# A change to a kernel

A Trainium2 kernel in raw Bass for eight cores. Each change is traced through the code before it is run; then its result is given, and at the end why.

## The inputs

From the reference program:

~~~python
D_MODEL = 1024
BATCH = 4
SEQ = 4096
DEPTH = 1
N_MEM = 256
CONV_WIDTH = D_MODEL
CONV_K = 3
POOL_WINDOWS = (2, 4, 8, 16)
POOL_GROUPS = len(POOL_WINDOWS)
POOL_WIDTH = D_MODEL
POOL_GROUP_DIM = POOL_WIDTH // POOL_GROUPS
X_HEADS = 4
X_HEAD_DIM = D_MODEL // X_HEADS
X_WIDTH = X_HEADS * X_HEAD_DIM
N_BRANCH = 3
D_FF = ((8 * D_MODEL // 3 + 255) // 256) * 256
EPS = 1e-6
IN_SPLITS = (CONV_WIDTH, CONV_WIDTH, CONV_WIDTH, POOL_WIDTH, X_WIDTH, D_MODEL, D_MODEL, D_MODEL)
D_IN = sum(IN_SPLITS)
kernel_name = "hybrid_gated_conv_pool_memxattn_block"
def setup_inputs(seed: int = 0) -> dict:
    key = jax.random.key(seed)
    ks = jax.random.split(key, 20)
    f32 = jnp.float32
    L = DEPTH
    def nrm(k, shape, fan_in):
        return jax.random.normal(k, shape, f32) * (fan_in ** -0.5)
    def gain(k, shape):
        return 1.0 + 0.05 * jax.random.normal(k, shape, f32)
    return {
        "x": jax.random.normal(ks[0], (BATCH, SEQ, D_MODEL), f32),
        "mem": jax.random.normal(ks[1], (BATCH, N_MEM, D_MODEL), f32),
        "norm_mix": gain(ks[2], (L, D_MODEL)),
        "w_in": nrm(ks[3], (L, D_MODEL, D_IN), D_MODEL),
        "conv_w": nrm(ks[4], (L, CONV_K, CONV_WIDTH), CONV_K),
        "w_conv_out": nrm(ks[5], (L, CONV_WIDTH, D_MODEL), CONV_WIDTH),
        "w_pool": nrm(ks[6], (L, POOL_GROUPS, POOL_GROUP_DIM, POOL_GROUP_DIM), POOL_GROUP_DIM),
        "pool_scale": gain(ks[7], (L, POOL_WIDTH)),
        "norm_mem": gain(ks[8], (L, D_MODEL)),
        "w_kv": nrm(ks[9], (L, D_MODEL, 2 * X_WIDTH), D_MODEL),
        "w_xattn_out": nrm(ks[10], (L, X_WIDTH, D_MODEL), X_WIDTH),
        "w_out": nrm(ks[11], (L, D_MODEL, D_MODEL), D_MODEL),
        "norm_ffn": gain(ks[12], (L, D_MODEL)),
        "w_gate": nrm(ks[13], (L, D_MODEL, D_FF), D_MODEL),
        "w_up": nrm(ks[14], (L, D_MODEL, D_FF), D_MODEL),
        "w_down": nrm(ks[15], (L, D_FF, D_MODEL), D_FF),
        "norm_final": gain(ks[16], (D_MODEL,)),
    }
~~~

## The kernel

This version passes the check below. Parts that the changes do not touch are left out, as marked.

~~~python
import numpy as np
import concourse.bass as bass
import concourse.mybir as mybir
from concourse.bass_utils import run_bass_kernel_spmd
F32 = mybir.dt.float32
BF16 = mybir.dt.bfloat16
AF = mybir.ActivationFunctionType
ALU = mybir.AluOpType
AX = mybir.AxisListType
P = 128
D = 1024
KC = 8
TM = 1024
HALO = 20
TH = TM + HALO
B3 = TH // 3
TOK0 = 32
HC = TOK0 + TM
NT = TM // P
DIN = 8192
DFF = 2816
NF = DFF // P
NMEM = 256
SW = 2048
RING = 12
EPS = 1e-6
# ... lines 27 to 33 stand in the diff
class Steps:
    def __init__(self, nc, known):
        self.nc, self.known = nc, known
        self.handles, self.count, self.over = {}, {}, {}
    def handle(self, sem):
        if sem not in self.handles:
            self.handles[sem] = self.nc.alloc_semaphore(sem)
        return self.handles[sem]
    def done(self, sem, *steps, by=1):
        self.count[sem] = self.count.get(sem, 0) + by
        for s in steps:
            assert s not in self.over, s
            self.over[s] = (sem, self.count[sem])
        return self.handle(sem), by
    def dma(self, sem, *steps):
        return self.done(sem, *steps, by=16)
    def at(self, *step):
        sem, value = self.known["over"][step] if self.known else ("counting", 1)
        return self.handle(sem), value
class Engine:
    def __init__(self, engine):
        self.engine, self.passed = engine, {}
    def wait_ge(self, sem, value):
        if self.passed.get(sem.name, 0) < value:
            self.passed[sem.name] = value
            self.engine.wait_ge(sem, value)
class Banks:
    def __init__(self):
        self.next, self.base, self.old, self.holder = 0, {}, {}, {}
    def turn(self, n):
        b = self.next
        while b + n > 8:
            b = 0
        self.next = (b + n) % 8
        return b
    def take(self, product, n):
        return self.put(product, self.turn(n), n)
    def put(self, product, b, n):
        self.base[product] = b
        self.old[product] = {self.holder[b + i] for i in range(n) if b + i in self.holder}
        self.holder.update((b + i, product) for i in range(n))
        return b
def ring_places():
    place, before, holder = {}, {}, {}
    turn, kept = 0, set()
    def new(*names):
        nonlocal turn
        for name in names:
            while turn % RING in kept:
                turn += 1
            s = turn % RING
            turn += 1
            place[name], before[name] = s, holder.get(s)
            holder[s] = name
# ... lines 88 to 102 left out
    new(*[("wo", 0, q) for q in range(4)])
    for g in range(4):
        conv(1, g)
    for g in range(4):
        new(("in", 1, G_X, g), ("PC", 1, g), ("in", 1, G_A, g), ("in", 1, G_P, g), ("co", 1, g), ("VO", 1, g))
        if g == 0:
            new(*[("xs", n) for n in XS])
            kept.update(place[("xs", n)] for n in XS)
# ... lines 111 to 117 stand in the diff
    users += [("pt", 0, i) for i in range(NT)] + [("h", 1, i) for i in range(NT)]
    users += [("c", 0, i) for i in range(NT)] + [("pt", 1, i) for i in range(NT)]
    return users + [("c", 1, t) for t in CO]
def tmp_tiles():
    order = [("y", 0, 0), ("x1", 0), ("x1", 4)]
    for i in range(NT):
        if 1 <= i <= 3:
# ... lines 125 to 132 stand in the diff
STAT.update({("b", i): 11 + i for i in range(NT)})
STAT.update({("o", i): 19 + i for i in range(NT)})
STAT.update({("x1", i): 27 + i for i in range(NT)})
STAT.update({("y", hf, i): 35 + hf * NT + i for hf in range(2) for i in range(NT)})
HB_USERS = hb_users()
HB_TURN = {user: n for n, user in enumerate(HB_USERS)}
TMP_OF = tmp_tiles()
PLACE, BEFORE = ring_places()
ROLES = ((0, 1, 5, 4, 6), (0, 5, 1, 4, 6))
def emit(nc, known):
    steps = Steps(nc, known)
    done, dma, at = steps.done, steps.dma, steps.at
    banks = Banks()
# ... lines 146 to 170 left out
    HA = sb("hA", (P, KC, HC), BF16)
    AR = sb("arena", (P, 44 * 1024), BF16)
    T = [sb("tmp%d" % i, (P, TH), F32) for i in range(7)]
    gBs = [sb("gB%d" % i, (P, D), F32) for i in range(2)]
    hb = [sb("hb%d" % i, (P, D), BF16) for i in range(4)]
# ... lines 176 to 179 left out
    stat = sb("stat", (P, 3 * NST), F32)
# ... lines 181 to 184 left out
    PS = nc.alloc_psum_tensor("ps", [P, 4096], F32)
# ... lines 186 to 190 left out
    actT = atoms(0, NF).rearrange("p (k t) -> p k t", k=NF)
    wdT = atoms(NF, NF).rearrange("p (k t) -> p k t", k=NF)
# ... lines 193 to 195 left out
    wx = [kT[:, :, :].rearrange("p k t -> p (k t)"), vT[:, :, :].rearrange("p k t -> p (k t)")]
# ... lines 197 to 202 left out
    def bank(b, n=1):
        return PS[:, b * 512:(b + n) * 512]
    def of(product, n=2):
        return bank(banks.base[product], n)
    def quarter(product, q):
        return PS[:, banks.base[product] * 512 + q * 256:banks.base[product] * 512 + (q + 1) * 256]
    def part(product, n):
        return PS[:, banks.base[product] * 512:banks.base[product] * 512 + n]
    def thirds(product):
        return of(product, 3).rearrange("p (n c) -> p n c", n=3)[:, :, 0:B3]
    def rg(slot, a, b):
        return ring[:, PLACE[slot], a:b]
# ... lines 215 to 226 left out
    def st(norm, which, n=1, rows=P):
        c = which * NST + STAT[norm]
        return stat[:rows, c:c + n]
# ... lines 230 to 243 left out
    def projected(product, hf):
        return thirds(product) if hf == 0 else of(product)
    def pool_tiles(w):
        out, src, k = [], 4, 1
        while k < w:
            dst = 5 if src in (4, 6) else 6
# ... lines 250 to 255 stand in the diff
        return (("in", 1, G_X, g), ("PC", 1, g)) if q == "X" else (("in", 1, G_A, g), ("in", 1, G_P, g))
    def pair_sum(q, n):
        k = ("T1", "T2", "T3", "T4").index(n)
        return pair_tiles[q][:, k * 512:(k + 1) * 512]
    def pair_block(slot, kh, j):
        return ring[:, PLACE[slot], :].rearrange("p (k n) -> p k n", k=KC)[:, kh * 4:(kh + 1) * 4, j % 2 * P:(j % 2 + 1) * P]
    def h_block(tk, kh):
        return HB[:, kh * 4:(kh + 1) * 4, tk * 512:(tk + 1) * 512]
# ... lines 264 to 272 left out
    L, R = slice(0, 512), slice(512, 1024)
    def tensor(engine):
        pe = Engine(engine)
        def room(product, n, b=None):
            b = banks.take(product, n) if b is None else banks.put(product, b, n)
            for old in sorted(banks.old[product], key=str):
                pe.wait_ge(*at("emptied", old))
            return b
        def matmuls(mms):
            ins = None
            for (o, l, r, s0, s1) in mms:
                ins = engine.matmul(o, l, r, start=s0, stop=s1)
            return ins
        def warm(n):
            matmuls([(bank(7), wb[:, 0:P], wb[:, 0:512], True, True) for _ in range(n)]).then_inc(
                *done("start_ps", ("warm", steps.count.get("start_ps", 0))))
        def transposed(product, user, rows, b=None):
            b = room(product, 1, b)
            pt = bank(b).bitcast(BF16).rearrange("p (k t) -> p k t", k=8)
            src = hbt(user)
            ins = None
            for kc in range(KC):
                ins = engine.transpose(pt[:, kc, 0:rows], src[:rows, kc * P:(kc + 1) * P], ident[:rows, :rows])
# ... lines 296 to 316 left out
        def project(kind, hf, j, slot, sem, history=False):
# ... lines 318 to 321 left out
                *done(sem, (kind, hf, j), *([("used", slot)] if j % 2 else [])))
# ... lines 323 to 346 left out
        def fold(g, which, hlf):
# ... lines 348 to 355 left out
            for q in range(4):
                kc = hlf * 4 + q
# ... lines 358 to 393 left out
        def pair_product(q, name, j, bk, w, x, first, *used):
            ins = None
            for k in range(4):
                ins = engine.matmul(bank(bk), w(k), x(k), start=first and k == 0, stop=k == 3, skip_group_check=True)
# ... lines 398 to 456 left out
        def product(name, hf, c, bk, w, x, first, *used):
            ins = None
            for k in range(4):
                ins = engine.matmul(bank(bk), w(k), x(k), start=first and k == 0, stop=k == 3, skip_group_check=True)
            ins.then_inc(*done("gu_ps", (name, hf, c), *used))
        def x_plain(tk, kh):
            return lambda k: HA[:, kh * 4 + k, TOK0 + tk * 512:TOK0 + (tk + 1) * 512]
        def last_product(hf, c):
            pe.wait_ge(*at("up 2", hf, c))
            product("P4", hf, c, banks.base[("guC", hf, c)], lambda k: wx[c % 2][:, 1024 + k * P:1024 + (k + 1) * P],
                    x_plain(1, 1), False)
        def gate_up(hf, c, between):
# ... lines 469 to 482 left out
            if c >= 1:
                last_product(hf, c - 1)
            between()
            banks.put(("guC", hf, c), bC, 1)
            pe.wait_ge(*at("P1 copied", hf, c))
            product("P6", hf, c, bC, ws(1024), sums("S2"), False)
            product("P2", hf, c, bA, ws(512), x_plain(0, 1), False)
            pe.wait_ge(*at("P5 kept", hf, c))
# ... lines 491 to 520 stand in the diff
            b = room(("gain", nb), 1)
            matmuls([(bank(b), ones, grow[:, nb * 512:(nb + 1) * 512], True, True)]).then_inc(
                *done("start_ps", ("gain", nb)))
        pe.wait_ge(*at("warm data"))
        warm(4)
        tile(0)
        warm(1)
# ... lines 528 to 544 left out
        banks.next = 7
# ... lines 546 to 552 left out
        def conv(hf, j, a=None, b=None, c=None):
# ... lines 554 to 588 left out
            conv(1, j, a=lambda k=k: score(1, k), c=lambda k=k: score(1, k + 1))
        for j in range(8):
            merge_pairs(j)
        for hf in range(2):
            for c in range(NF):
                gate_up(hf, c, lambda: o_tile(1, 2 * c - 5) if hf == 0 and 3 <= c <= 6 else None)
# ... lines 595 to 602 stand in the diff
            return engine.activation(out=out, in_=in_, func=func, **kw)
        def root(norm, n=1, rows=P):
            return fn(st(norm, 1, n, rows), st(norm, 0, n, rows), AF.Sqrt, bias=EPS, scale=1.0 / D)
        def a_squares(i):
            src, rows = a_source(i)
            act.wait_ge(*at("x", i))
            if i >= 3:
                act.wait_ge(*at("a root", i - 3))
            fn(T[(2, 3, 5)[i % 3]][:rows, 0:D], src, AF.Square, accum_out=st(("a", i), 0, 1, rows)).then_inc(
                *done("norm_act", ("a squared", i)))
            act.wait_ge(*at("a squared", i))
            root(("a", i), 1, rows).then_inc(*done("norm_act", ("a root", i)))
        def a_take(i):
            act.wait_ge(*at("tp", i))
            fn(c_tile(i - 1), bank(banks.base[("tp", i)]).bitcast(BF16).rearrange("p (k t) -> p k t", k=8),
               AF.Copy).then_inc(*done("take_act", ("h", 0, i), ("emptied", ("tp", i))))
        act.wait_ge(*at("small ones"))
        fn(tmp16[:, 0:1], tmp16[:, 1:2], AF.Sqrt).then_inc(*done("norm_act", ("table",)))
# ... lines 621 to 628 left out
        for j in range(2):
            act.wait_ge(*at("gain", 1) if j == 0 else at("a root", 8))
            for k, (off, n) in enumerate(FIRST):
                act.wait_ge(*at("C", 0, j, k))
                fn(ca_of(j)[:, off:off + n], part(("C", 0, j, k), n), AF.Copy).then_inc(
# ... lines 634 to 677 left out
        def softmax(hf, i):
# ... lines 679 to 686 left out
            for h in range(4):
                ins = fn(ex[:, h * 256:(h + 1) * 256], quarter(("score", hf, i), h), AF.Exp, bias=sm[:, c + h:c + h + 1],
                         scale=1.0, accum_out=sm[:, c + 4 + h:c + 5 + h])
# ... lines 690 to 766 left out
        def norm2(user, name, src):
            act.wait_ge(*at(*hb_last(user)))
            fn(hbt(user)[:, :], src, AF.Square, accum_out=st(name, 0)).then_inc(*done("norm_act", ("squared",) + name))
            act.wait_ge(*at("squared", *name))
            root(name).then_inc(*done("norm_act", ("root",) + name))
# ... lines 772 to 810 left out
        def merge_pairs(j):
# ... lines 812 to 817 left out
            act.wait_ge(*at("up stash", j))
            fn(T[4][:, HALO - 16:HALO], ust[:, j, :], AF.Copy).then_inc(*done("gate_act", ("history", j)))
# ... lines 820 to 828 left out
            fn(T[1][:, 0:TM], T[1][:, 0:TM], AF.Sigmoid).then_inc(*done("gate_act", ("Gp gate", 1, j)))
# ... lines 830 to 836 left out
        def silu(hf, c):
            out = T[roles(hf, c)[2]]
            act.wait_ge(*at("P2", hf, c))
            act.wait_ge(*at("P4", hf, c))
            if c >= 2:
                act.wait_ge(*at("act", hf, c - 2))
            elif hf == 0:
                act.wait_ge(*at("merged", 1, 7))
            else:
                act.wait_ge(*at("y squared", 0, NT - 1) if c == 0 else at("out", 0, 6))
            fn(out[:, 0:TM], of(("guA", hf, c)), AF.Silu).then_inc(
# ... lines 848 to 854 stand in the diff
        def y_tile(hf, i):
            return T[TMP_OF[("y", hf, i)]][:, 0:D]
        def gate_up(hf, c):
            kept = T[roles(hf, c)[0]]
            act.wait_ge(*at("P1", hf, c))
            for old in sorted(banks.old[("guC", hf, c)], key=str):
                act.wait_ge(*at("emptied", old))
            fn(bank(banks.base[("guC", hf, c)]), bank(banks.base[("guA", hf, c)]), AF.Copy).then_inc(
                *done("ffn_act", ("P1 copied", hf, c)))
            act.wait_ge(*at("P5", hf, c))
            if c >= 1:
                act.wait_ge(*at("up 2", hf, c - 1))
            elif hf == 0:
                act.wait_ge(*at("A merged", 1, 7))
            else:
                act.wait_ge(*at("y squared", 0, NT - 2))
            fn(kept[:, L], bank(banks.base[("guY", hf, c)]), AF.Copy).then_inc(*done("ffn_act", ("P5 kept", hf, c)))
            if c >= 1:
                silu(hf, c - 1)
            act.wait_ge(*at("P6", hf, c))
            if c >= 1:
                act.wait_ge(*at("up 1", hf, c - 1))
# ... lines 877 to 902 stand in the diff
        silu(0, NF - 1)
        for i in range(NT):
            if 1 <= i <= 4:
# ... lines 906 to 917 stand in the diff
            return engine.tensor_tensor(out=out, in0=in0, in1=in1, op=op)
        def scaled(dst, src, norm, gi, rows=P):
            return engine.scalar_tensor_tensor(out=dst, in0=src, scalar=st(norm, 2, 1, rows), in1=gBs[gi][:rows, :],
                                               op0=ALU.mult, op1=ALU.mult)
        def a_norm(i):
            src, rows = a_source(i)
            dve.wait_ge(*at("a root", i))
            engine.reciprocal(out=st(("a", i), 2, 1, rows), in_=st(("a", i), 1, 1, rows)).then_inc(
# ... lines 926 to 930 left out
            scaled(hbt(("tp", i))[:rows, :], src, ("a", i), 0, rows).then_inc(*done("norm_dve", ("a normed", i)))
        def a_take(i):
            dve.wait_ge(*at("tp", i))
            pt = bank(banks.base[("tp", i)]).bitcast(BF16).rearrange("p (k t) -> p k t", k=8)
            dst, src = (HA[:, :, TOK0 - HALO:TOK0], pt[:, :, 0:HALO]) if i == 0 else (c_tile(i - 1), pt)
            engine.tensor_copy(out=dst, in_=src).then_inc(*done("take_dve", ("h", 0, i), ("emptied", ("tp", i))))
        engine.memset(tmp16[:, :], 1.0).then_inc(*done("take_dve", ("small ones",)))
        engine.memset(ones, 1.0).then_inc(*done("take_dve", ("ones",)))
        for nb in range(2):
            dve.wait_ge(*at("gain", nb))
            engine.tensor_copy(out=gBs[0][:, nb * 512:(nb + 1) * 512], in_=bank(banks.base[("gain", nb)])).then_inc(
                *done("take_dve", ("first gain", nb), ("emptied", ("gain", nb))))
        engine.memset(T[4][:, 0:512], 0.5).then_inc(*done("take_dve", ("warm data",)))
        dve.wait_ge(*at("first gain", 1))
# ... lines 945 to 1104 left out
        def pooled(hf, j):
            grp, w, up = j // 2, 2 << (j // 2), T[4]
            sums, last, free = pool_tiles(w)
# ... lines 1108 to 1113 left out
            ins = engine.scalar_tensor_tensor(out=po[:, 0:TM], in0=T[last][:, HALO:TH], scalar=1.0 / w, in1=up[:, HALO:TH],
                                              op0=ALU.mult, op1=ALU.subtract)
            if hf == 0:
# ... lines 1117 to 1121 left out
                ins = tt(po[:, 0:16], tmp16[:, :], up[:, HALO:HALO + 16], ALU.subtract)
            ins.then_inc(*done("merge_dve", ("pooled", hf, j)))
            return po
        def x_sums(hf, p):
            x11, x12, x21, x22 = x_quarter(0, 0, p), x_quarter(0, 1, p), x_quarter(1, 0, p), x_quarter(1, 1, p)
            dve.wait_ge(*at("c", hf, p))
            dve.wait_ge(*at("c", hf, p + 4))
            if hf == 0 and p == 0:
                for n in XS:
                    dve.wait_ge(*at("used", BEFORE[("xs", n)]))
            tt(x_sum("S1", p), x21, x22, ALU.add)
            tt(x_sum("S3", p), x11, x21, ALU.subtract).then_inc(*done("sum_dve", ("x sums taken", hf, p)))
            dve.wait_ge(*at("x sums taken", hf, p))
            tt(x_sum("S2", p), x_sum("S1", p), x11, ALU.subtract).then_inc(*done("sum_dve", ("x S2", hf, p)))
            dve.wait_ge(*at("x S2", hf, p))
            tt(x21, x12, x_sum("S2", p), ALU.subtract).then_inc(*done("sum_dve", ("x sums", hf, p)))
# ... lines 1138 to 1144 left out
        def norm2(user, name, src):
            dve.wait_ge(*at("root", *name))
            engine.reciprocal(out=st(name, 2), in_=st(name, 1)).then_inc(*done("norm_dve", ("rstd",) + name))
            dve.wait_ge(*at("rstd", *name))
            dve.wait_ge(*at("third gain"))
            scaled(hbt(user)[:, :], src, name, 0).then_inc(*done("norm_dve", ("normed",) + name))
# ... lines 1151 to 1211 left out
        def w_sum_a(hf, c):
            s = ("gu", hf, c)
            quads = rg(s, 0, SW).rearrange("p (a b) -> p a b", a=4)
            dve.wait_ge(*at("loaded", s))
            if c >= 2:
                dve.wait_ge(*at("P7", hf, c - 2))
            tt(wx[c % 2][:, 0:1024].rearrange("p (a b) -> p a b", a=2), quads[:, 2:4, :], quads[:, 0:4:2, :],
               ALU.subtract).then_inc(*done("sum_dve", ("w T1 T3", hf, c)))
            dve.wait_ge(*at("w T1 T3", hf, c))
            tt(rg(s, 1024, 1536), rg(s, 1536, 2048), wx[c % 2][:, 0:512], ALU.subtract).then_inc(
                *done("sum_dve", ("w T2", hf, c)))
        def w_sum_b(hf, c):
            s = ("gu", hf, c)
            dve.wait_ge(*at("w T2", hf, c))
            if c >= 2:
                dve.wait_ge(*at("P4", hf, c - 2))
            tt(wx[c % 2][:, 1024:1536], rg(s, 512, 1024), rg(s, 1024, 1536), ALU.subtract).then_inc(
                *done("sum_dve", ("w sums", hf, c)))
# ... lines 1230 to 1273 left out
        def y_tile(hf, i):
            return T[TMP_OF[("y", hf, i)]][:, 0:D]
        def last_norm(hf, i):
            dve.wait_ge(*at("y root", hf, i))
            engine.reciprocal(out=st(("y", hf, i), 2), in_=st(("y", hf, i), 1)).then_inc(*done("norm_dve", ("y rstd", hf, i)))
            dve.wait_ge(*at("y rstd", hf, i))
            dve.wait_ge(*at("fourth gain"))
            scaled(y_tile(hf, i), y_tile(hf, i), ("y", hf, i), 1).then_inc(*done("norm_dve", ("y normed", hf, i)))
        def activated(hf, c):
            up, si = roles(hf, c)[1:]
            dve.wait_ge(*at("silu", hf, c))
            dve.wait_ge(*at("up 1", hf, c))
            dve.wait_ge(*at("up 2", hf, c))
            if hf == 1 and c == 0:
                dve.wait_ge(*at("down", 0, NT - 1))
            tt(actT[:, c, :], T[si][:, 0:TM], T[up][:, 0:TM], ALU.mult).then_inc(*done("ffn_dve", ("act", hf, c)))
        def up_1(hf, c):
            kept, up = roles(hf, c)[:2]
            dve.wait_ge(*at("P3", hf, c))
            dve.wait_ge(*at("P1+P6 kept", hf, c))
            if hf == 1 and c < 2:
                dve.wait_ge(*at("out", 0, (5, 4)[c]))
            tt(T[up][:, L], bank(banks.base[("guY", hf, c)]), T[kept][:, R], ALU.add).then_inc(
                *done("ffn_dve", ("up 1", hf, c), ("emptied", ("guY", hf, c))))
        def up_2(hf, c):
            kept, up = roles(hf, c)[:2]
            dve.wait_ge(*at("P7", hf, c))
            dve.wait_ge(*at("P5 kept", hf, c))
            tt(T[up][:, R], bank(banks.base[("guC", hf, c)]), T[kept][:, L], ALU.add).then_inc(
                *done("ffn_dve", ("up 2", hf, c)))
        def gate_up(hf, c):
            if c >= 1:
                up_2(hf, c - 1)
            if c + 1 < NF:
                w_sum_a(hf, c + 1)
            if hf == 0 and 3 <= c <= 6:
                o_add(1, 2 * c - 6)
            if c + 1 < NF:
                w_sum_b(hf, c + 1)
            if c >= 1:
                activated(hf, c - 1)
            elif hf == 1:
# ... lines 1316 to 1370 stand in the diff
            old = BEFORE[slot]
            if old:
                pool.wait_ge(*at("used", old))
                if old[0] in ("PC", "VO") and old[1] == 0:
                    pool.wait_ge(*at("stored", old))
            engine.dma_start(out=rg(slot, 0, SW), in_=src).then_inc(*dma("slot%d" % PLACE[slot], ("loaded", slot)))
# ... lines 1377 to 1381 left out
        engine.dma_start(out=ident[:, :], in_=ident_d.ap()).then_inc(*dma("ident_loaded", ("ident",)))
# ... lines 1383 to 1395 left out
        engine.dma_start(out=atoms(42, 2), in_=w_pool_d.ap()).then_inc(*dma("wpool_loaded", ("wpool",)))
# ... lines 1397 to 1436 left out
    def sync(engine):
        sp = Engine(engine)
# ... lines 1439 to 1442 left out
        engine.dma_start(out=grow, in_=gains_d[0, 0:1, :]).then_inc(*dma("grow_loaded", ("grow",)))
        engine.dma_start(out=T[6][0:HALO, 0:D], in_=x_d[0:HALO, :]).then_inc(*dma("x0_loaded", ("x", 0)))
        for i in range(NT):
            engine.dma_start(out=xs(i), in_=x_rows(i)).then_inc(*dma("x%d_loaded" % (i + 1), ("x", i + 1)))
        engine.dma_start(out=small[:, :], in_=small_d.ap()).then_inc(*dma("small_loaded", ("small",)))
        engine.dma_start(out=gBs[1][:, :], in_=gains_d[1]).then_inc(*dma("gain1_loaded", ("second gain",)))
# ... lines 1449 to 1453 left out
        engine.dma_start(out=a_scr.ap(), in_=atoms(16, 8)).then_inc(*dma("a_stored", ("A stored",)))
# ... lines 1455 to 1497 left out
        for j in range(8):
            if j in (2, 3, 5, 6):
                first = {2: 0, 3: 2, 5: 4, 6: 6}[j]
# ... lines 1501 to 1505 left out
                if first < 4:
                    sp.wait_ge(*at("h", 1, first + 1))
                    for i in (first + 4, first + 5):
                        load_b(i)
            if j == 6:
                sp.wait_ge(*at("b normed", 7))
                engine.dma_start(out=gBs[0][:, :], in_=gains_d[2]).then_inc(*dma("gain0_loaded", ("third gain",)))
# ... lines 1513 to 1517 left out
        sp.wait_ge(*at("VO", 0, 7))
        sp.wait_ge(*at("A stored"))
        engine.dma_start(out=atoms(8, 8), in_=a_scr.ap()).then_inc(*dma("a_loaded", ("A back",)))
        for i in range(NT + 2):
            if i >= 2:
                sp.wait_ge(*at("normed", "o", i - 2))
# ... lines 1524 to 1533 left out
            store_x1(1, i)
            if i + 3 < NT:
                load_o(1, i + 3)
        def load_tmp(name, hf, tile, step):
            order = list(TMP_OF)
            n = order.index(name)
            if n < 2:
# ... lines 1541 to 1550 stand in the diff
                sp.wait_ge(*at("normed", *order[n - 5]))
            sp.wait_ge(*at("x1 stored", hf, tile))
            engine.dma_start(out=T[TMP_OF[name]][:, 0:D], in_=x1_scr[hf, tile]).then_inc(
                *dma("tmp%d_loaded" % TMP_OF[name], step))
        def load_y(hf, i):
            load_tmp(("y", hf, i), hf, i, ("y in", hf, i))
        def load_x1(t):
            load_tmp(("x1", t), 1, t, ("x1 back", t))
        def store_out(hf, i):
            r0 = hf * TM + i * P
            sp.wait_ge(*at("y normed", hf, i))
            engine.dma_start(out=out_d[r0:r0 + P, :], in_=T[TMP_OF[("y", hf, i)]][:, 0:D]).then_inc(
# ... lines 1563 to 1566 left out
        for i in range(NT):
            if 2 <= i <= 5:
                for t in CO[2 * i - 4:2 * i - 2]:
                    sp.wait_ge(*at("normed", "x1", t))
                    sp.wait_ge(*at("P4", 0, NF - 1))
                    transpose(("c", 1, t), c_tile(t))
            if 1 <= i <= 3:
                for t in CO[2 * i:2 * i + 2]:
                    load_x1(t)
# ... lines 1576 to 1585 stand in the diff
            engine.dma_start(out=out_d[r0:r0 + P, k * 512:(k + 1) * 512], in_=T[q][:, k * 512:(k + 1) * 512]).then_inc(
                *dma("last%d_stored" % k, ("last out", k)))
        for hf in range(2):
            for i in range(NT - hf):
                sp.wait_ge(*at("out", hf, i))
        for k in range(2):
            sp.wait_ge(*at("last out", k))
# ... lines 1593 to 1605 left out
def _host_inputs(inputs):
# ... lines 1607 to 1609 left out
    B, S, _ = x.shape
# ... lines 1611 to 1636 left out
    for c in range(N_CORES):
        b, half = c // 2, c % 2
# ... lines 1639 to 1658 left out
def kernel(**inputs):
    in_maps, (B, S) = _host_inputs(inputs)
# ... lines 1661 to 1665 left out
    for c in range(N_CORES):
        b, half = c // 2, c % 2
        out[b, half * 2 * TM:(half + 1) * 2 * TM] = np.asarray(res.results[c]["out"], dtype=np.float32)
    return out
~~~

## The check

Each version is built for the chip and then run in the instruction-level simulator with its race detector on. The run must end, and the outputs must be finite and agree with the reference within bounds. A version can fail by a data race, a semaphore race, a deadlock, NaN or inf, wrong values, a read of memory that it has not written, or a refusal by the build. The simulator fills memory that was never written with NaN and refuses most reads of bytes that still belong to an earlier tile.

## Change 1, to the kernel above

~~~diff
--- before.py
+++ after.py
@@ -27,7 +27,7 @@
 N_CORES = 8
 B_A, C_A, U_A, G_A, G_P, G_X = 0, 1, 2, 5, 6, 7
 FIRST = ((0, HALO + 3 * P), (HALO + 3 * P, 3 * P), (HALO + 6 * P, 2 * P))
-LASTB = ((0, 512), (512, 256), (768, 256))
+LASTB = ((512, 512), (0, 512))
 CO = (0, 4, 1, 5, 2, 6, 3, 7)
 WD = (4, 5, 6, 8, 9, 10, 12, 13, 14, 16, 17)
 XS = ("S1", "S2", "S3")
@@ -111,7 +111,10 @@
     new(*[("gu", 0, c) for c in range(4)])
     new(*[("wo", 1, q) for q in range(4)])
     new(*[("gu", 0, c) for c in range(4, NF)])
-    new(*[("gu", 1, c) for c in range(NF)])
+    new(*[("gu", 1, c) for c in range(4)])
+    new(*[("td", n) for n in range(4)])
+    kept.update(place[("td", n)] for n in range(4))
+    new(*[("gu", 1, c) for c in range(4, NF)])
     return place, before
 def hb_users():
     users = [("tp", i) for i in range(NT + 1)] + [("tpm", mt) for mt in range(2)]
@@ -125,8 +128,11 @@
             order += [("x1", t) for t in CO[2 * i:2 * i + 2]]
         if i + 1 < NT:
             order.append(("y", 0, i + 1))
-    order += [("y", 1, i) for i in range(NT)]
-    return {name: 2 + n % 5 for n, name in enumerate(order)}
+    tiles = {name: 2 + n % 5 for n, name in enumerate(order)}
+    tiles.update({("y", 1, i): t for i, t in enumerate((5, 1, 0, 4, 6, 5, 1, 0))})
+    return tiles
+DSUM = (3, 4, 6, 7, 9, 11, 12, 14, 16, 17, 19)
+KD = NF // 2
 NST = 56
 STAT = {("a", i): i for i in range(NT + 1)}
 STAT.update({("mem", mt): 9 + mt for mt in range(2)})
@@ -250,6 +256,28 @@
             out.append((src, dst, k))
             src, k = dst, 2 * k
         return out, src, (6 if src == 5 else 5)
+    def d_block(kh, kc, nb):
+        return wdT[:, kh * KD + kc, nb * 512:(nb + 1) * 512]
+    def d_sum(n, kc):
+        if n == "T1":
+            return d_block(0, kc, 1)
+        i = kc * 3 + ("T2", "T3", "T4").index(n)
+        c = i % 4 * 512
+        if i < 16:
+            return rg(("td", i // 4), c, c + 512)
+        if i < 24:
+            return hb[(i - 16) // 2][:, i % 2 * 512:(i % 2 + 1) * 512]
+        if i < 32:
+            return T[2 + (i - 24) // 4][:, 0:TM].bitcast(BF16)[:, c:c + 512]
+        return wx[0][:, 1536:2048]
+    def act_block(i, kh):
+        return actT[:, kh * KD:(kh + 1) * KD, i * P:(i + 1) * P]
+    def act_sum(p, n):
+        if n == "S2":
+            return act_block(2 * p + 1, 0)
+        k = (p % 2 * 3 + ("S1", "S3", "S4").index(n)) * KD * P
+        return HA[:, :, :].rearrange("p k t -> p (k t)")[:, k:k + KD * P].rearrange("p (k t) -> p k t", k=KD)
+    scrap = wx[0][:, 0:D]
     h_sums = {"S1": atoms(40, 2), "S2": atoms(42, 2), "S3": wx[1], "S4": wx[0]}
     pair_tiles = {"X": atoms(32, 2), "A": atoms(34, 2)}
     def pair_slots(q, g):
@@ -491,30 +519,74 @@
             product("P3", hf, c, bY, ws(1536), x_plain(1, 0), False, ("used", s))
             pe.wait_ge(*at("P1+P6 kept", hf, c))
             product("P7", hf, c, bC, we(512), sums("S3"), False)
-        def down(hf, i):
-            last = hf == 1 and i == NT - 1
+        def down(i):
             def group(b, kcs):
                 return matmuls([(bank(b + nb), actT[:, kc, i * P:(i + 1) * P], wdT[:, kc, nb * 512:(nb + 1) * 512],
                                  kc == 0, kc == NF - 1) for nb in range(2) for kc in kcs])
-            if last:
-                b = banks.turn(3)
-                for k, (c0, n) in enumerate(LASTB):
-                    room(("down", 1, i, k), 1, b + k)
-                    matmuls([(PS[:, (b + k) * 512:(b + k) * 512 + n], actT[:, kc, i * P:(i + 1) * P], wdT[:, kc, c0:c0 + n],
-                              kc == 0, kc == NF - 1) for kc in range(NF)]).then_inc(*done("down_ps", ("down", 1, i, k)))
-                return
-            b = room(("down", hf, i), 2)
+            b = room(("down", 0, i), 2)
             if i == 0:
                 pe.wait_ge(*at("w_down"))
-                pe.wait_ge(*at("act", hf, 7))
-                group(b, range(8)).then_inc(*done("down_ps", ("down opened", hf)))
-                last_product(hf, NF - 1)
-                pe.wait_ge(*at("act", hf, NF - 3))
-                group(b, range(8, NF - 2)).then_inc(*done("down_ps", ("down begun", hf)))
-                pe.wait_ge(*at("act", hf, NF - 1))
-                group(b, (NF - 2, NF - 1)).then_inc(*done("down_ps", ("down", hf, i)))
-            else:
-                group(b, range(NF)).then_inc(*done("down_ps", ("down", hf, i)))
+                pe.wait_ge(*at("act", 0, 7))
+                group(b, range(8)).then_inc(*done("down_ps", ("down opened",)))
+                last_product(0, NF - 1)
+                pe.wait_ge(*at("act", 0, NF - 3))
+                group(b, range(8, NF - 2)).then_inc(*done("down_ps", ("down begun",)))
+                pe.wait_ge(*at("act", 0, NF - 1))
+                group(b, (NF - 2, NF - 1)).then_inc(*done("down_ps", ("down", 0, i)))
+            else:
+                group(b, range(NF)).then_inc(*done("down_ps", ("down", 0, i)))
+        def down_product(p, name, bk, x, w, first):
+            ins = None
+            for m in range(KD):
+                ins = engine.matmul(bank(bk), x[:, m, :], w(m), start=first and m == 0, stop=m == KD - 1,
+                                    skip_group_check=True)
+            return ins.then_inc(*done("down_ps", ("d " + name, p)))
+        def down_p1(p):
+            room(("dA", p), 1, (0, 6)[p % 2])
+            pe.wait_ge(*at("act", 1, KD - 1))
+            down_product(p, "P1", banks.base[("dA", p)], act_block(2 * p, 0), lambda m: d_block(0, m, 0), True)
+        def down_p2(p):
+            pe.wait_ge(*at("act", 1, NF - 1))
+            pe.wait_ge(*at("dP1 copied", p))
+            down_product(p, "P2", banks.base[("dA", p)], act_block(2 * p, 1), lambda m: d_block(1, m, 0), False)
+        def down_p5(p):
+            room(("dY", p), 1, (2, 3)[p % 2])
+            banks.put(("dC", p), (1, 7)[p % 2], 1)
+            pe.wait_ge(*at("d T1", KD - 1))
+            pe.wait_ge(*at("d S1", p))
+            down_product(p, "P5", banks.base[("dY", p)], act_sum(p, "S1"), lambda m: d_sum("T1", m), True)
+        def down_p6(p):
+            pe.wait_ge(*at("dP1 copied", p))
+            pe.wait_ge(*at("d S2", p))
+            down_product(p, "P6", banks.base[("dC", p)], act_sum(p, "S2"), lambda m: d_sum("T2", m), False)
+        def down_p3(p):
+            pe.wait_ge(*at("d P5 added", p))
+            pe.wait_ge(*at("d S4", p))
+            down_product(p, "P3", banks.base[("dY", p)], act_sum(p, "S4"), lambda m: d_block(1, m, 1), False)
+        def down_p7(p):
+            pe.wait_ge(*at("d P1+P6 added", p))
+            down_product(p, "P7", banks.base[("dC", p)], act_sum(p, "S3"), lambda m: d_sum("T3", m), False)
+        def down_p4(p):
+            pe.wait_ge(*at("d P7 added", p))
+            down_product(p, "P4", banks.base[("dC", p)], act_block(2 * p + 1, 1), lambda m: d_sum("T4", m), False)
+        def down_pairs():
+            down_p1(0)
+            last_product(1, NF - 1)
+            down_p1(1)
+            for p in range(4):
+                if p == 0:
+                    down_p2(0)
+                if p >= 2:
+                    down_p1(p)
+                down_p5(p)
+                if p:
+                    down_p4(p - 1)
+                down_p6(p)
+                if p:
+                    down_p2(p)
+                down_p3(p)
+                down_p7(p)
+            down_p4(3)
         pe.wait_ge(*at("grow"))
         pe.wait_ge(*at("ones"))
         for nb in range(2):
@@ -595,8 +667,11 @@
                 if hf == 0 and 2 <= c <= 5:
                     o_tile(1, 2 * c - 4)
             banks.next = 6
-            for i in range(NT):
-                down(hf, i)
+            if hf == 0:
+                for i in range(NT):
+                    down(i)
+            else:
+                down_pairs()
     def scalar(engine):
         act = Engine(engine)
         def fn(out, in_, func, **kw):
@@ -848,7 +923,7 @@
                 *done("ffn_act", ("silu", hf, c), ("emptied", ("guA", hf, c)), ("emptied", ("guC", hf, c))))
         def last_norm_squares(hf, i, src):
             act.wait_ge(*at("y", hf, i))
-            fn(T[i % 2][:, 0:D], src, AF.Square, accum_out=st(("y", hf, i), 0)).then_inc(
+            fn(scrap if hf else T[i % 2][:, 0:D], src, AF.Square, accum_out=st(("y", hf, i), 0)).then_inc(
                 *done("norm_act", ("y squared", hf, i)))
             act.wait_ge(*at("y squared", hf, i))
             root(("y", hf, i)).then_inc(*done("norm_act", ("y root", hf, i)))
@@ -877,26 +952,36 @@
             fn(kept[:, R], bank(banks.base[("guC", hf, c)]), AF.Copy).then_inc(*done("ffn_act", ("P1+P6 kept", hf, c)))
             if hf == 1 and c == 0:
                 last_norm_squares(0, NT - 1, y_tile(0, NT - 1))
-        def down(hf, i):
-            if hf == 1 and i == NT - 1:
-                return last_tile()
-            if not (hf == 0 and i == NT - 1):
-                last_norm_squares(hf, i, y_tile(hf, i))
+        def down_pairs():
+            for p in range(4):
+                act.wait_ge(*at("d P1", p))
+                act.wait_ge(*at("P4", 1, NF - 1))
+                if p < 2:
+                    for old in sorted(banks.old[("dC", p)], key=str):
+                        act.wait_ge(*at("emptied", old))
+                else:
+                    act.wait_ge(*at("y", 1, 2 * p - 3))
+                fn(bank(banks.base[("dC", p)]), bank(banks.base[("dA", p)]), AF.Copy).then_inc(
+                    *done("down_act", ("dP1 copied", p)))
+                if p:
+                    last_norm_squares(1, 2 * p - 1, y_tile(1, 2 * p - 1))
+                last_norm_squares(1, 2 * p, y_tile(1, 2 * p))
+            last_tile()
         def last_tile():
             q, i = TMP_OF[("y", 1, NT - 1)], NT - 1
             c = STAT[("y", 1, i)]
             for k, (c0, n) in enumerate(LASTB):
                 act.wait_ge(*at("y part", k))
-                fn(T[1][:, c0:c0 + n], T[q][:, c0:c0 + n], AF.Square, accum_out=stat[:, c + k:c + k + 1]).then_inc(
+                fn(scrap[:, c0:c0 + n], T[q][:, c0:c0 + n], AF.Square, accum_out=stat[:, c + k:c + k + 1]).then_inc(
                     *done("norm_act", ("y part squared", k)))
             act.wait_ge(*at("y mean 2"))
-            act.wait_ge(*at("y part squared", 2))
-            fn(stat[:, NST + c:NST + c + 1], stat[:, c + 2:c + 3], AF.Sqrt, bias=stat[:, c:c + 1], scale=1.0 / D).then_inc(
+            act.wait_ge(*at("y part squared", 1))
+            fn(stat[:, NST + c:NST + c + 1], stat[:, c + 1:c + 2], AF.Sqrt, bias=stat[:, c:c + 1], scale=1.0 / D).then_inc(
                 *done("norm_act", ("y root", 1, i)))
             act.wait_ge(*at("y rstd", 1, i))
-            for k in range(3):
+            for k in range(2):
                 act.wait_ge(*at("y gained", k))
-            engine.mul(out=T[q][:, 512:1024], in_=T[0][:, 512:1024], mul=stat[:, 2 * NST + c:2 * NST + c + 1]).then_inc(
+            engine.mul(out=T[q][:, 512:1024], in_=T[4][:, 512:1024], mul=stat[:, 2 * NST + c:2 * NST + c + 1]).then_inc(
                 *done("norm_act", ("y half", 1)))
         for c in range(NF):
             gate_up(0, c)
@@ -906,12 +991,12 @@
                 for t in CO[2 * i - 2:2 * i]:
                     act.wait_ge(*at("x1 back", t))
                     norm2(("c", 1, t), ("x1", t), T[TMP_OF[("x1", t)]][:, 0:D])
-            down(0, i)
+            if i < NT - 1:
+                last_norm_squares(0, i, y_tile(0, i))
         for c in range(NF):
             gate_up(1, c)
         silu(1, NF - 1)
-        for i in range(NT):
-            down(1, i)
+        down_pairs()
     def vector(engine):
         dve = Engine(engine)
         def tt(out, in0, in1, op):
@@ -1316,55 +1401,124 @@
                 last_norm(0, NT - 1)
             if hf == 0 and 3 <= c <= 6:
                 o_add(1, 2 * c - 5)
+            if hf == 1 and c in DSUM:
+                d_sums(DSUM.index(c))
             up_1(hf, c)
-        def down(hf, i):
-            if hf == 0:
-                if 3 <= i <= 6:
-                    x_sums(1, i - 3)
-                if 1 <= i <= 4:
-                    for t in CO[2 * i - 2:2 * i]:
-                        norm2(("c", 1, t), ("x1", t), T[TMP_OF[("x1", t)]][:, 0:D])
-                if i == NT - 1:
-                    w_sum_a(1, 0)
-                    w_sum_b(1, 0)
-            dve.wait_ge(*at("y in", hf, i))
-            if hf == 1 and i == NT - 1:
-                return last_tile()
-            dve.wait_ge(*at("down", hf, i))
-            tt(y_tile(hf, i), of(("down", hf, i)), y_tile(hf, i), ALU.add).then_inc(
-                *done("res_dve", ("y", hf, i), ("emptied", ("down", hf, i))))
-            if not (hf == 0 and i == NT - 1):
-                last_norm(hf, i)
+        def down(i):
+            if 3 <= i <= 6:
+                x_sums(1, i - 3)
+            if 1 <= i <= 4:
+                for t in CO[2 * i - 2:2 * i]:
+                    norm2(("c", 1, t), ("x1", t), T[TMP_OF[("x1", t)]][:, 0:D])
+            if i == NT - 1:
+                w_sum_a(1, 0)
+                w_sum_b(1, 0)
+            dve.wait_ge(*at("y in", 0, i))
+            dve.wait_ge(*at("down", 0, i))
+            tt(y_tile(0, i), of(("down", 0, i)), y_tile(0, i), ALU.add).then_inc(
+                *done("res_dve", ("y", 0, i), ("emptied", ("down", 0, i))))
+            if i < NT - 1:
+                last_norm(0, i)
+        def d_sums(kc):
+            if kc == 0:
+                dve.wait_ge(*at("down", 0, NT - 1))
+                dve.wait_ge(*at("out", 0, NT - 1))
+                for n in range(4):
+                    dve.wait_ge(*at("used", BEFORE[("td", n)]))
+                for t in CO[4:]:
+                    dve.wait_ge(*at("c", 1, t))
+            tt(d_sum("T3", kc), d_block(1, kc, 1), d_block(0, kc, 1), ALU.subtract).then_inc(
+                *done("sum_dve", ("d T3", kc)))
+            dve.wait_ge(*at("d T3", kc))
+            tt(d_sum("T2", kc), d_sum("T3", kc), d_block(0, kc, 0), ALU.add).then_inc(*done("sum_dve", ("d T2", kc)))
+            dve.wait_ge(*at("d T2", kc))
+            tt(d_sum("T4", kc), d_block(1, kc, 0), d_sum("T2", kc), ALU.subtract).then_inc(*done("sum_dve", ("d T4", kc)))
+            tt(d_sum("T1", kc), d_block(0, kc, 1), d_block(0, kc, 0), ALU.subtract).then_inc(
+                *done("sum_dve", ("d T1", kc)))
+        def s_sums_a(p):
+            a11, a21, a22 = act_block(2 * p, 0), act_block(2 * p + 1, 0), act_block(2 * p + 1, 1)
+            if p == 0:
+                dve.wait_ge(*at("P4", 1, NF - 1))
+                dve.wait_ge(*at("act", 1, NF - 1))
+            elif p >= 2:
+                dve.wait_ge(*at("d P7", p - 2))
+            tt(act_sum(p, "S1"), a21, a22, ALU.add).then_inc(*done("sum_dve", ("d S1", p)))
+            tt(act_sum(p, "S3"), a11, a21, ALU.subtract).then_inc(*done("sum_dve", ("d S3", p)))
+        def s_sums_b(p):
+            dve.wait_ge(*at("d S3", p))
+            tt(act_sum(p, "S2"), act_sum(p, "S1"), act_block(2 * p, 0), ALU.subtract).then_inc(
+                *done("sum_dve", ("d S2", p)))
+        def s_sums_c(p):
+            dve.wait_ge(*at("d S2", p))
+            tt(act_sum(p, "S4"), act_block(2 * p, 1), act_sum(p, "S2"), ALU.subtract).then_inc(
+                *done("sum_dve", ("d S4", p)))
+        def y_add(i, half, product, *names):
+            y = y_tile(1, i)[:, half]
+            tt(y, bank(banks.base[product]), y, ALU.add).then_inc(*done("res_dve", *names))
+        def down_pairs():
+            s_sums_a(0)
+            s_sums_b(0)
+            s_sums_c(0)
+            for p in range(4):
+                a, b = 2 * p, 2 * p + 1
+                dve.wait_ge(*at("y in", 1, a))
+                dve.wait_ge(*at("y in", 1, b))
+                dve.wait_ge(*at("d P5", p))
+                y_add(b, R, ("dY", p), ("d P5 added", p))
+                if p:
+                    dve.wait_ge(*at("d P4", p - 1))
+                    y_add(b - 2, L, ("dC", p - 1), ("y", 1, b - 2), ("emptied", ("dC", p - 1)))
+                if p < 3:
+                    s_sums_a(p + 1)
+                dve.wait_ge(*at("d P6", p))
+                y_add(a, R, ("dC", p), ("d P1+P6 added", p))
+                if p < 3:
+                    s_sums_b(p + 1)
+                if p:
+                    last_norm(1, b - 2)
+                dve.wait_ge(*at("d P2", p))
+                y_add(a, L, ("dA", p), ("d P2 added", p), ("emptied", ("dA", p)))
+                if p < 3:
+                    s_sums_c(p + 1)
+                dve.wait_ge(*at("d P3", p))
+                dve.wait_ge(*at("d P1+P6 added", p))
+                y_add(a, R, ("dY", p), ("y", 1, a), ("emptied", ("dY", p)))
+                dve.wait_ge(*at("d P7", p))
+                dve.wait_ge(*at("d P5 added", p))
+                y_add(b, R, ("dC", p), ("d P7 added", p), *([("y part", 0)] if p == 3 else []))
+                last_norm(1, a)
+            last_tile()
         def last_tile():
             q, i = TMP_OF[("y", 1, NT - 1)], NT - 1
             c = STAT[("y", 1, i)]
-            dve.wait_ge(*at("y squared", 1, i - 1))
+            dve.wait_ge(*at("out", 1, 3))
             for k, (c0, n) in enumerate(LASTB):
                 y = T[q][:, c0:c0 + n]
-                dve.wait_ge(*at("down", 1, i, k))
-                tt(y, part(("down", 1, i, k), n), y, ALU.add).then_inc(*done("res_dve", ("y part", k)))
+                if k:
+                    dve.wait_ge(*at("d P4", 3))
+                    tt(y, bank(banks.base[("dC", 3)]), y, ALU.add).then_inc(*done("res_dve", ("y part", k)))
                 dve.wait_ge(*at("y part", k))
-                tt(T[0][:, c0:c0 + n], y, gBs[1][:, c0:c0 + n], ALU.mult).then_inc(*done("norm_dve", ("y gained", k)))
-                if k == 1:
-                    dve.wait_ge(*at("y part squared", 1))
-                    tt(stat[:, c:c + 1], stat[:, c:c + 1], stat[:, c + 1:c + 2], ALU.add).then_inc(
-                        *done("norm_dve", ("y mean 1",)))
-                    dve.wait_ge(*at("y mean 1"))
+                tt(T[4][:, c0:c0 + n], y, gBs[1][:, c0:c0 + n], ALU.mult).then_inc(*done("norm_dve", ("y gained", k)))
+                if k == 0:
+                    dve.wait_ge(*at("y part squared", 0))
                     engine.tensor_scalar(out=stat[:, c:c + 1], in0=stat[:, c:c + 1], scalar1=1.0 / D, scalar2=EPS,
                                          op0=ALU.mult, op1=ALU.add).then_inc(*done("norm_dve", ("y mean 2",)))
             dve.wait_ge(*at("y root", 1, i))
             rs = stat[:, 2 * NST + c:2 * NST + c + 1]
             engine.reciprocal(out=rs, in_=stat[:, NST + c:NST + c + 1]).then_inc(*done("norm_dve", ("y rstd", 1, i)))
             dve.wait_ge(*at("y rstd", 1, i))
-            engine.tensor_scalar(out=T[q][:, 0:512], in0=T[0][:, 0:512], scalar1=rs, scalar2=None, op0=ALU.mult).then_inc(
+            engine.tensor_scalar(out=T[q][:, 0:512], in0=T[4][:, 0:512], scalar1=rs, scalar2=None, op0=ALU.mult).then_inc(
                 *done("norm_dve", ("y half", 0)))
         for hf in range(2):
             for c in range(NF):
                 gate_up(hf, c)
             up_2(hf, NF - 1)
             activated(hf, NF - 1)
-            for i in range(NT):
-                down(hf, i)
+            if hf == 0:
+                for i in range(NT):
+                    down(i)
+            else:
+                down_pairs()
     def gpsimd(engine):
         pool = Engine(engine)
         def load(slot, src):
@@ -1541,10 +1695,15 @@
                 sp.wait_ge(*at("merged", 1, 7))
             elif n < 5:
                 sp.wait_ge(*at("act", 0, NF - 1))
+            elif name in (("y", 1, 0), ("y", 1, 1)):
+                sp.wait_ge(*at("act", 1, NF - 2))
             elif name == ("y", 1, 2):
-                sp.wait_ge(*at("act", 1, NF - 2))
-            elif name in (("y", 1, 1), ("y", 1, 3)):
+                sp.wait_ge(*at("up 1", 1, NF - 1))
+                sp.wait_ge(*at("up 2", 1, NF - 1))
+            elif name in (("y", 1, 3), ("y", 1, 4)):
                 sp.wait_ge(*at("act", 1, NF - 1))
+            elif name[:2] == ("y", 1):
+                sp.wait_ge(*at("out", 1, tile - 5))
             elif order[n - 5][0] == "y":
                 sp.wait_ge(*at("out", *order[n - 5][1:]))
             else:
@@ -1576,10 +1735,12 @@
             if i + 1 < NT:
                 load_y(0, i + 1)
             store_out(0, i)
-        load_y(1, 0)
+        for i in range(5):
+            load_y(1, i)
         for i in range(NT - 1):
-            load_y(1, i + 1)
             store_out(1, i)
+            if i + 5 < NT:
+                load_y(1, i + 5)
         q, r0 = TMP_OF[("y", 1, NT - 1)], TM + (NT - 1) * P
         for k in range(2):
             sp.wait_ge(*at("y half", k))
~~~

### Trace

1. Hunks in order.
 - `LASTB` becomes (512,512),(0,512).
 - Four ring slots `("td", n)` are taken after `("gu", 1, 3)` and kept.
 - `y(1,i)` moves to tiles T5,1,0,4,6,5,1,0; `DSUM` and `KD=11` are added.
 - `d_sum`, `act_sum` and `scrap` place sums in td slots, `hb`, T2/T3, `wx[0]`, `wdT`, `actT` and `HA`.
 - PE: the half-1 `down` becomes seven products per tile pair, in banks dA (0,6), dY (2,3), dC (1,7).
 - ACT: P1 copies dA→dC; squares go to `scrap`; `last_tile` has two parts.
 - DVE: `d_sums`, `s_sums_*`, `y_add`, a new `last_tile`.
 - SP: new waits before the `y(1,·)` loads, five loads up front.

2. Algebra. S1=A21+A22, S2=S1−A11, S3=A11−A21, S4=A12−S2. T3=B22−B12, T2=T3+B11, T4=B21−T2, T1=B12−B11.
 - aL gets dA = P1+P2.
 - aR gets dC (P1+P6) and then dY (P5+P3).
 - bR gets P5 and then P1+P6+P7.
 - bL gets P1+P6+P7+P4, with P4=A22·T4.

 The four output blocks come out as A·B, signs included.

3. Sizes. Index `i` runs 0..32: 0–15 in four td slots of 2048, 16–23 in four `hb` tiles of 1024, 24–31 in T2,T3 (1024 fp32 = 2048 bf16 each), 32 in `wx[0][1536:2048]`. `HA` holds 8·1056=8448, and six sums of 11·128=1408 make 8448 exactly.

4. Do the d_sum homes still belong to others at c=3 of half 1?
 - Nine unkept slots turn, so td0..3 follow gu(0,17..20), and DVE waits for each `("used", BEFORE[...])`.
 - `hb`: the last four users are c(1,t) for t in `CO[4:]`, all waited.
 - T2: the tile order gives y(0,7) n=15 → 2+0=2, and `out(0,7)` is waited.
 - T3: n=1,6,11, the last being x1 7, whose norm feeds c(1,7), also waited; x1 7's load itself followed out(0,2).
 - `wx[0][1536:2048]`: the printed w sums write only 0:1536.

 Each home is vacated by a printed wait.

5. In-place weight sum: T1 overwrites B12. T3 also reads B12, but `wait "d T3"` stands before T2, T4 and T1. Half 0's matmuls on `wdT` ended by `at("down", 0, NT - 1)`, which also carries the `w_down` load. PE's P1 reads only `d_block(0,m,0)`, never rewritten. P5 waits for `("d T1", 10)`; T2..T4 of every kc have lower counts on the same `sum_dve`, so the later products are covered.

6. In-place activation sum: S2 overwrites A21. `s_sums_b` waits for `d S3`, the later of A21's two readers, and S1 is counted earlier. `HA` is freed by `P4(1,21)`; for p=2 the slot waits for `d P7(0)`, after P5(0) and P3(0). The Trainium skill's TensorE page says MATMULs complete in program order, so S1, S3 and S4 of pair 0 have all been read.

7. Is `scrap` = `wx[0][:,0:1024]` free? The weights of c=20 live there, and last_product(1,20) reads them. ACT waits for `P4(1,NF-1)` before any use. Successive squares are separated by `wait "y squared"`; the two last parts use disjoint halves.

8. Tiles. The old waits tell half 1's roles: up T5/T4 (out(0,5), out(0,4)), silu T1/T6 (y squared(0,7), out(0,6)), kept T0; `roles` itself is left out, but it agrees with `ROLES[1]`. Loads: y0→T5 and y1→T1 after act(1,20); y2→T0 after up 1 and up 2 of 21; y3→T4 and y4→T6 after act(1,21); y5,6,7 after out(1,0),(1,1),(1,2). T4 as `last_tile` scratch waits for out(1,3). All match.

9. Banks. `room` waits for the old holder's emptied. The bank choice in gate_up is left out. dA(0)=0 is taken before `last_product(1,21)`; were c=21 in bank 0 this would block. The half-0 code before the change opened 6,7 ahead of the last product, so 6,7 lie outside c=21. The new set (0,1,2 for pair 0; 3 first used after the last product) fits three banks per c with c=20 in 0–2 and c=21 in 3–5; the printed lines do not contradict it. For dC(0) and dC(1) ACT waits for the old holders; for p≥2 for `y(1,2p-3)`, which is exactly the P4 read emptying dC(p-2).

10. Written bits. P6 runs with start False onto an ACT-written bank. The Trainium skill's PSUM page says such a matmul adds where the bit is set, and ACT does not change bits. Bank 7 was last fully written by half 0's `down` (turns 6,0,2,4: i=4) with start at kc 0, 512 columns and 128 rows; bank 1 by full-width gate-up products or `down`. Bits are set, so it adds. For dA and dY, P1 and P5 use start True.

11. Same-bank overlap? P2 waits for `dP1 copied`; P3 for `d P5 added`; P7 for `d P1+P6 added`; P4 for `d P7 added`; DVE waits for each product before reading. Every handover is signalled.

12. Queue cycle? PE for p=1: P5(1), P4(0), P6(1), P2(1), P3(1), P7(1). DVE for p=1: P5 add, P4(0) add, S1/S3(2), P6 add, S2(2), norm y1, P2, S4(2), P3, P7, norm y2. ACT for p=1: copy, squares y1, squares y2. P6(1) needs copy(1), behind squares y0, which needs P3(0) only. Norm y1 needs squares y1 after copy(1), already issued. P1(2) needs emptied dA(0), from p=0. SP: store 0, load 5, store 1, load 6, store 2, load 7; pair 2 needs y5, pair 3 needs y6,y7, whose stores follow norms 0,1,2. In pair 3 no later work is needed. No cycle.

13. RAW on y: the second aR add waits for `d P1+P6 added`, the second bR add for `d P5 added`. `y(1,b)` follows the R add on the same `res_dve`. In `last_tile`, stat c=50 takes R's squares scaled plus EPS, c+1=51 the rest, under 56; Sqrt waits for both. `y half 0` reads T4 after `y rstd`, which counts past `y gained 1`. Each closes.

14. Semaphores. The loads on `tmp5`, `tmp1`, `tmp0` repeat only after the earlier store. The store's semaphore name is left out.

15. Riskiest new access: P6 accumulating in dC over ACT's copy, closed by `at("dP1 copied", p)` and the set bits. Precision is a lesser concern: the extra bf16 sums resemble the gate-up ones, though the bound is unseen. The forecast is that it runs clean.

Verdict before the run: it passes the check (chance of passing: 80 in 100).

### Result

The version passed the check. It also gave the right result on a Trainium2 chip.

## Why change 1 passed

A near version failed with a data race:

~~~text
PsumBankConflict: PSUM bank conflict (core 0): DVE READ(ps) and the earlier PE WRITE(ps) both use PSUM bank 7, partitions 0-31, and nothing orders them: the earlier instruction is PE instruction #5277 and engine DVE is only synchronized with PE instructions through #5266.
Prior Instruction I-5993 :  PE Matmult out=[dt.float32@ps_set+3840:[[4096, 128], [1, 256]]] in=[dt.bfloat16@kT_set+1792:[[2048, 128], [1, 256]], dt.bfloat16@arena_set+22400:[[45056, 128], [1, 128]]] start_tensor_calc=False stop_tensor_calc=True tile_size=(128, 128) tile_position=(0, 0)  update:S[down_ps]++1
[cut]
~~~

From that version to this one (the hunks that bear on the fault; one other is left out):

~~~diff
--- before.py
+++ after.py
@@ -28,5 +28,5 @@
 B_A, C_A, U_A, G_A, G_P, G_X = 0, 1, 2, 5, 6, 7
 FIRST = ((0, HALO + 3 * P), (HALO + 3 * P, 3 * P), (HALO + 6 * P, 2 * P))
-LASTB = ((512, 512), (0, 256), (256, 256))
+LASTB = ((512, 512), (0, 512))
 CO = (0, 4, 1, 5, 2, 6, 3, 7)
 WD = (4, 5, 6, 8, 9, 10, 12, 13, 14, 16, 17)
@@ -536,9 +536,9 @@
             else:
                 group(b, range(NF)).then_inc(*done("down_ps", ("down", 0, i)))
-        def down_product(p, name, bk, x, w, first, c0=0, n=512):
+        def down_product(p, name, bk, x, w, first):
             ins = None
             for m in range(KD):
-                ins = engine.matmul(PS[:, bk * 512 + c0:bk * 512 + c0 + n], x[:, m, :], w(m)[:, c0:c0 + n],
-                                    start=first and m == 0, stop=m == KD - 1, skip_group_check=True)
+                ins = engine.matmul(bank(bk), x[:, m, :], w(m), start=first and m == 0, stop=m == KD - 1,
+                                    skip_group_check=True)
             return ins.then_inc(*done("down_ps", ("d " + name, p)))
         def down_p1(p):
@@ -569,7 +569,5 @@
         def down_p4(p):
             pe.wait_ge(*at("d P7 added", p))
-            for k, (c0, n) in enumerate(((0, 512),) if p < 3 else LASTB[1:]):
-                down_product(p, "P4" if p < 3 else "P4 part %d" % (k + 1), banks.base[("dC", p)], act_block(2 * p + 1, 1),
-                             lambda m: d_sum("T4", m), False, c0, n)
+            down_product(p, "P4", banks.base[("dC", p)], act_block(2 * p + 1, 1), lambda m: d_sum("T4", m), False)
         def down_pairs():
             down_p1(0)
@@ -1498,13 +1496,10 @@
                 y = T[q][:, c0:c0 + n]
                 if k:
-                    dve.wait_ge(*at("d P4 part %d" % k, 3))
-                    tt(y, bank(banks.base[("dC", 3)])[:, c0:c0 + n], y, ALU.add).then_inc(*done("res_dve", ("y part", k)))
+                    dve.wait_ge(*at("d P4", 3))
+                    tt(y, bank(banks.base[("dC", 3)]), y, ALU.add).then_inc(*done("res_dve", ("y part", k)))
                 dve.wait_ge(*at("y part", k))
                 tt(T[4][:, c0:c0 + n], y, gBs[1][:, c0:c0 + n], ALU.mult).then_inc(*done("norm_dve", ("y gained", k)))
-                if k == 1:
-                    dve.wait_ge(*at("y part squared", 1))
-                    tt(stat[:, c:c + 1], stat[:, c:c + 1], stat[:, c + 1:c + 2], ALU.add).then_inc(
-                        *done("norm_dve", ("y mean 1",)))
-                    dve.wait_ge(*at("y mean 1"))
+                if k == 0:
+                    dve.wait_ge(*at("y part squared", 0))
                     engine.tensor_scalar(out=stat[:, c:c + 1], in0=stat[:, c:c + 1], scalar1=1.0 / D, scalar2=EPS,
                                          op0=ALU.mult, op1=ALU.add).then_inc(*done("norm_dve", ("y mean 2",)))
~~~

The easiest place to break is the last tile's tail, where DVE drains a PSUM bank that PE may still be filling. `down_p5` puts `("dC", 3)` at `(1, 7)[p % 2]`, bank 7. Here P4 of pair 3 is one product over all 512 columns, and in `last_tile` DVE reads the bank only after `dve.wait_ge(*at("d P4", 3))`. Its 11 matmuls are then complete, and no printed line writes bank 7 afterwards.

The near version split that product by `LASTB[1:]` into columns 0:256 and 256:512 of the same bank. DVE waited for `"d P4 part %d" % k` and read part 1 while PE could still write part 2. The message shows this: `ps_set+3840` is 7·512+256, the start of part 2. The unordered #5277 lies 11 (`KD`) after #5266, so DVE was synchronized through the end of part 1 and no further.

The message states the conflict by bank and partitions, not by address. The Trainium skill's PSUM page agrees: two engines on one bank and quadrant collide even at disjoint columns.

The other bank handovers are ordered the same way: P3 waits `d P5 added`, P7 waits `d P1+P6 added`, P4 waits `d P7 added`, and P2 and P6 wait `dP1 copied`.

The trace in hindsight. The forecast was right. Step 11 decided it: "DVE waits for each product before reading" covers the P4 read of bank 7, though it does not walk the last tile's bank by number; step 15 ranked the P6 accumulation as riskier.

Step 7 is false: "last_product(1,20) reads them". It reads `wx[0]` from 1024 to 1536, outside `scrap`, which is 0:1024; the `P4(1,NF-1)` wait still closes the place.

Step 12 is false: squares y0 "needs P3(0) only". The add that counts `("y", 1, 0)` also waits `d P1+P6 added` and follows the `d P2` wait in DVE's order; no cycle results.

Steps 8, 9, 10 and 14 rested partly on left-out lines (roles, gate-up banks, a store's semaphore). The result settles those doubts and step 15's precision doubt.

To carry over. When a product's evacuation is split or regrouped, check that a reader's wait covers every TensorE write to that bank and quadrant that does not itself wait for the read, not only the columns being read.
